# A change to a kernel

A Trainium2 kernel in raw Bass. Each change is traced through the code before it is run; then its result is given, and at the end why.

## The inputs

From the reference program:

~~~python
D_MODEL = 1024
BATCH = 1
SEQ = 512
DEPTH = 2
CHUNK = 64
MEM_LEN = 256
Q_BLOCK = 128
RMS_EPS = 1e-6
NEG_INF = -1e30
FOX_HEAD_DIM = 64
FOX_HEADS = (D_MODEL // 2) // FOX_HEAD_DIM
DIFF_QK_DIM = 64
DIFF_V_DIM = 2 * DIFF_QK_DIM
DIFF_HEADS = (D_MODEL // 2) // DIFF_V_DIM
ATTN_IN_WIDTH = 3 * FOX_HEADS * FOX_HEAD_DIM + FOX_HEADS + DIFF_HEADS * (4 * DIFF_QK_DIM + DIFF_V_DIM)
MLSTM_HEADS = 4
MLSTM_V_DIM = D_MODEL // MLSTM_HEADS
MLSTM_QK_DIM = MLSTM_V_DIM // 2
MLSTM_CONV = 4
MLSTM_IN_WIDTH = 2 * MLSTM_HEADS * MLSTM_QK_DIM + 2 * MLSTM_HEADS * MLSTM_V_DIM + 2 * MLSTM_HEADS
XATTN_HEADS = 4
XATTN_HEAD_DIM = D_MODEL // XATTN_HEADS
D_FF = 256 * math.ceil(8 * D_MODEL / 3 / 256)
FFN_CONV = 3
N_EVEN = (DEPTH + 1) // 2
N_ODD = DEPTH // 2
DEPTH_2 = 1
A_WIDTH = D_MODEL // 2
A_HEAD = 64
A_HEADS = A_WIDTH // A_HEAD
A_DECAY_RANK = 64
A_ICLR_RANK = 64
A_GATE_RANK = 128
GN_EPS = 64e-5
B_WIDTH = D_MODEL // 2
B_BLOCKS = 8
B_BLOCK = B_WIDTH // B_BLOCKS
def setup_inputs(seed=0):
    out = dict(first_inputs(seed))
    for name, value in second_inputs(seed + 1).items():
        if name != "x":
            out[name + "_2"] = value
    return out
def setup_inputs(seed=0):
    import zlib
    import numpy as np
    out = dict(_drawn_inputs(seed))
    spreads = {}
    factors = {'xattn_norm': 8.0,
     'mem_norm': 3.641,
     'diff_lk1': 4.104,
     'diff_lq2': 4.137,
     'mlstm_b_i': 62.53,
     'mlstm_head_norm': 3.059,
     'w2_2': 2.888,
     'a0_2': 3.747,
     'lnx_g_2': 8.0,
     'lnx_b_2': 18.074,
     'b_rgate_2': 26.23,
     'b_igate_2': 6.768,
     'b_rg_2': 8.49,
     'b_re_2': 10.85,
     'g_final_2': 9.606,
     'conv_b_2': 2.695,
     'g_ffn_2': 2.857,
     'b_ada_f_2': 3.122}
    for name, (base, spread) in spreads.items():
        noise = np.random.default_rng([zlib.crc32(name.encode()), seed]).standard_normal(out[name].shape)
        drawn = base * np.exp(spread * noise) if base else spread * noise
        out[name] = __import__('jax').numpy.asarray(drawn.astype(out[name].dtype))
    for name, factor in factors.items():
        out[name] = (out[name] * factor).astype(out[name].dtype)
    return out
~~~

## The kernel

This version passes the check below. Parts that the changes do not touch are left out, as marked.

~~~python
import math
from contextlib import ExitStack
import concourse.bass as bass
import numpy as np
from concourse import mybir
ACT = mybir.ActivationFunctionType
ALU = mybir.AluOpType
AX = mybir.AxisListType
F32 = mybir.dt.float32
F32R = mybir.dt.float32r
I32 = mybir.dt.int32
P = 128
T = 512
D = 1024
KT = D // P
TT = T // P
# ... lines 17 to 26 left out
FOX_PAIRS = 4
DIFF_HEADS = 4
FOX_HEADS = 8
# ... lines 30 to 38 left out
MOE_TILES = EXPERTS + MORE
# ... lines 40 to 72 left out
    def did(self, ins):
        self.n += 1
        return ins.then_inc(self.sem, 1)
    def wait(self):
        self.eng.wait_ge(self.sem, self.base + self.n)
class Core:
# ... lines 79 to 85 left out
        self.mix, self.mix_r = two_names(nc, ctx, "mix", [P, KT, T])
        self.memn = sb("memn", [P, KT, MEM])
        self.square = sb("square", [P, 2, T])
        self.std = sb("std", [P, T])
        self.rstd = sb("rstd", [P, T])
# ... lines 91 to 106 left out
        self.bank = [ctx.enter_context(nc.psum_tensor(f"bank{b}", [P, 512], F32)) for b in range(8)]
# ... lines 108 to 114 left out
    def clear(self, numbers):
        numbers = sorted(numbers)
        first = numbers[0]
        for a, b in zip(numbers, numbers[1:] + [None]):
            if b != a + 1:
                self.nc.gpsimd.sem_clear(range(first, a + 1))
                first = b
# ... lines 122 to 145 left out
class Norm:
    def __init__(self, g, ctx, gain, shift=None, out=None, lo=None):
        nc = g.nc
        self.g, self.gain, self.shift, self.bank = g, gain, shift, g.bank[7]
# ... lines 150 to 163 left out
    def scalar_squares(self, act):
        g = self.g
        for k in range(KT):
            if k >= 2:
                act.wait_ge(self.summed, k - 1)
            g.nc.scalar.activation(g.square[:, k % 2, :], g.x[:, k, :], ACT.Square).then_inc(self.squared, 1)
    def scalar_rest(self, act):
# ... lines 171 to 173 left out
        if self.lo is not None:
            for k in range(KT):
                act.wait_ge(self.scaled, k + 1)
                g.nc.scalar.activation(self.split[k].hi, self.lo[:, k, :], ACT.Copy).then_inc(self.rounded, 1)
# ... lines 178 to 188 left out
    def vector(self, dve):
        g = self.g
        dve.wait_ge(self.std_ready, 1)
        g.nc.vector.reciprocal(g.rstd[:, :], g.std[:, :]).then_inc(self.rstd_ready, 1)
        dve.wait_ge(self.rstd_ready, 1)
        if self.lo is not None:
            for k in range(KT):
                g.nc.vector.scalar_tensor_tensor(self.lo[:, k, :], g.x[:, k, :], self.gain[:, k:k + 1], g.rstd[:, :],
                                                 ALU.mult, ALU.mult).then_inc(self.scaled, 1)
                if k % 2:
                    dve.wait_ge(self.rounded, k)
                    g.nc.vector.tensor_tensor(self.split[k - 1].lo, self.lo[:, k - 1, :], self.split[k - 1].hi,
                                              ALU.subtract).then_inc(self.split_dve, 1)
# ... lines 202 to 205 left out
    def gpsimd(self, pool):
        for k in range(1, KT, 2):
            pool.wait_ge(self.rounded, k + 1)
            self.g.nc.gpsimd.tensor_tensor(self.split[k].lo, self.lo[:, k, :], self.split[k].hi, ALU.subtract).then_inc(self.split_pool, 1)
# ... lines 210 to 233 left out
def stage_setup(g, coming):
    nc = g.nc
    with ExitStack() as ctx:
# ... lines 237 to 274 left out
        def _(act):
            act.wait_ge(mem_in, 16)
            for k in range(KT):
                if k >= 2:
                    act.wait_ge(summed, k - 1)
                nc.scalar.activation(g.square[:, k % 2, 0:MEM], g.memn[:, k, :], ACT.Square).then_inc(squared, 1)
# ... lines 281 to 294 left out
        def _(dve):
# ... lines 296 to 301 left out
            own.did(nc.vector.reciprocal(g.rstd[:, 0:MEM], g.std[:, 0:MEM]))
            own.wait()
            for k in range(KT):
                own.did(nc.vector.tensor_tensor(g.memn[:, k, :], g.memn[:, k, :], g.rstd[:, 0:MEM], ALU.mult))
            dve.wait_ge(dots_exp, 1)
            own.did(nc.vector.scalar_tensor_tensor(g.neg_lam[:, :], lam[:, 1:2], -LAMBDA_INIT, lam[:, 0:1],
                                                   ALU.add, ALU.subtract))
def stage_dense_residual(g, units, coming, src, gate=None, modulation=False):
# ... lines 310 to 312 left out
    with ExitStack() as ctx:
# ... lines 314 to 320 left out
        def steps(eng, step, cut=0):
            def alone(i):
                for b in range(2):
                    step(i, b, 2 * i + b, slice(2 * i + b, 2 * i + b + 1), i < cut or (i == cut and b == 0))
# ... lines 325 to 345 left out
        def _(act):
            if beside:
                beside.scalar(act)
            def step(i, b, k, tile, early):
# ... lines 350 to 352 left out
                nc.scalar.activation(w[b].hi[:, :], units.rows(b, 0, D, 0, D), ACT.Copy).then_inc(w_rounded, 1)
                nc.scalar.activation(s[b].hi[:, :], src[:, tile, :].rearrange("p a n -> p (a n)"), ACT.Copy).then_inc(s_rounded, 1)
# ... lines 355 to 358 left out
        def _(pool):
            def step(i, b, k, tile, early):
                pool.wait_ge(w_rounded, k + 1)
                pool.sem_inc(passed, 1)
                nc.gpsimd.tensor_tensor(w[b].lo[:, :], units.rows(b, 0, D, 0, D), w[b].hi[:, :], ALU.subtract).then_inc(w_split, 1)
                pool.wait_ge(s_rounded, k + 1)
                pool.sem_inc(passed, 1)
                nc.gpsimd.tensor_tensor(s[b].lo[:, :], src[:, tile, :].rearrange("p a n -> p (a n)"), s[b].hi[:, :],
                                        ALU.subtract).then_inc(s_split, 1)
            steps(pool, step)
        @block.tensor
        def _(pe):
            def step(i, b, k, tile, early):
                first = isinstance(i, int) and k == 0
# ... lines 373 to 375 left out
                for m in range(KT):
                    mm = split_products(nc, g.bank[m][:, :], w[b].cut(m * P, (m + 1) * P), Split(s[b].hi[:, :], s[b].lo[:, :]), first, last)
# ... lines 378 to 386 left out
        def _(dve):
            if beside:
                beside.vector(dve)
            for m in range(KT):
                dve.wait_ge(done, m + 1)
                here = g.x[:, m, :]
                if gate is None:
                    nc.vector.tensor_tensor(here, g.bank[m][:, :], here, ALU.add).then_inc(read, 1)
                else:
# ... lines 396 to 402 stand in the diff
NLOG = len(LOGITS)
LOGITS_READ = {bank: n + 1 for n, (bank, _, _) in enumerate(LOGITS)}
PROJECTED = (3, 4, 5)
TURN_EVEN, TURN_ODD, VALUES, V_TURNED, HEAD_MEAN = 0, 1, 0, 1, 7
BLOCKS = (3, 2, 1, 0)
def stage_attention(g, units, coming):
    nc = g.nc
    units.begin()
# ... lines 411 to 417 stand in the diff
    with ExitStack() as ctx:
        sem, sb = g.stage(ctx, "attention")
        proj_done, q_ready, k_ready, vT_ready, vt_done, v_ready = (
            sem(n) for n in ("proj_done", "q_ready", "k_ready", "vT_ready", "vt_done", "v_ready"))
        logits_done, max_done, exp_done, p_ready = (sem(n) for n in ("logits_done", "max_done", "exp_done", "p_ready"))
        turned_done, turned_even, turned_odd = (sem(n) for n in ("turned_done", "turned_even", "turned_odd"))
        values_done, mixed, step = sem("values_done"), sem("mixed"), sem("step")
        gate_done, gate_read, gate_turned, gate_abs, gate_exp, log_ready, sums_done, sums_rounded, forget_ready = (
            sem(n) for n in ("gate_done", "gate_read", "gate_turned", "gate_abs", "gate_exp", "log_ready", "sums_done", "sums_rounded",
                             "forget_ready"))
        constants, masks_ready = sem("constants"), sem("masks_ready")
        head_squared, head_summed, head_std, head_rstd = (sem(n) for n in ("head_squared", "head_summed", "head_std", "head_rstd"))
# ... lines 430 to 438 left out
        sub_gain = sb("sub_gain", [P, 1])
        w_forget = Split(sb("forget_hi", [P, KT * FOX_HEADS], F32R)[:, :], sb("forget_lo", [P, KT * FOX_HEADS], F32R)[:, :])
        z = sb("z", [FOX_HEADS, T])
        gate = [sb(f"gate{j}", [P, TT * FOX_HEADS]) for j in range(5)]
        logs = sb("logs", [P, TT, K])
        later = sb("later", [P, T])
        F_r = sb("forget_sums", [K, T], F32R)
        heads = sb("heads", [K, FOX_HEADS])
        pick = sb("pick", [K, FOX_HEADS, P], F32R)
# ... lines 448 to 452 left out
        def _(sp):
            for u in range(2, UNITS):
                sp.wait_ge(proj_done, 3 * (u - 2) + 3)
                units.load(sp, u // 2, u % 2)
            sp.wait_ge(proj_done, 3 * UNITS)
            first_loads(sp, coming)
        @block.tensor
        def _(pe):
            def project(u, j):
                if j == 0:
                    pe.wait_ge(w_split, u + 1)
                if u > 0:
                    pe.wait_ge(exp_done, NLOG * (u - 1) + LOGITS_READ[PROJECTED[j]])
                for k in range(KT):
                    c = (k * 3 + j) * P
                    mm = split_products(nc, g.bank[PROJECTED[j]][:, :], w[u % 2].cut(c, c + P), xn[k], k == 0, k == KT - 1)
                mm.then_inc(proj_done, 1)
# ... lines 470 to 476 stand in the diff
                        pe.wait_ge(vT_ready, u + 1)
                    for n, (qb, c) in enumerate(one[2]):
                        keys = (qb + 1) * P
                        for bank, m, _ in (one, two):
                            half = slice(m * HALF, (m + 1) * HALF)
                            nc.tensor.matmul(g.bank[bank][:, c:c + keys], qT[half, qb * P:(qb + 1) * P], kT[half, 0:keys],
# ... lines 483 to 489 stand in the diff
                                                  (causal_r if u in FOX_UNITS else chunked_r)[:, :], start=False, stop=True)
                            if n == len(places) - 1:
                                mm.then_inc(logits_done, 1)
            def values(u):
                for turned in (turned_even, turned_odd):
                    pe.wait_ge(turned, groups[u + 1] // 2)
                for kb in range(TT):
                    for m in range(maps[u]):
                        own = slice(m * HALF, (m + 1) * HALF) if u in FOX_UNITS else slice(0, P)
                        mm = nc.tensor.matmul(g.bank[VALUES][own, kb * P:T], v[:, kb, own], probs_T[:, m, kb, kb * P:T],
# ... lines 500 to 506 left out
            def turn(u, m):
                if m == 0:
                    pe.wait_ge(mixed, u)
# ... lines 510 to 518 left out
            def head_mean(u):
                pe.wait_ge(head_squared, heads_before(u) + 1)
                if u + 1 < UNITS:
                    pe.wait_ge(exp_done, NLOG * (u + 1) + LOGITS_READ[HEAD_MEAN])
                nc.tensor.matmul(g.bank[HEAD_MEAN][:, :], g.mean_128[:, :], g.square[:, 0, :], start=True, stop=True)\
                  .then_inc(head_summed, 1)
            norm.tensor(pe)
            pe.wait_ge(forget_split, 1)
            for k in range(KT):
                norm.wait_tile(pe, k)
                mm = split_products(nc, g.bank[6][0:FOX_HEADS, :], w_forget.cut(k * FOX_HEADS, (k + 1) * FOX_HEADS), xn[k],
                                    k == 0, k == KT - 1)
            mm.then_inc(gate_done, 1)
            project(0, 0)
            pe.wait_ge(gate_read, 1)
            for t in range(TT):
                mm = nc.tensor.transpose(g.bank[7][:, t * FOX_HEADS:(t + 1) * FOX_HEADS], z[:, t * P:(t + 1) * P],
# ... lines 536 to 547 stand in the diff
                logits(u)
                if u > 0:
                    values(u - 1)
# ... lines 551 to 557 stand in the diff
                turn(u, 0)
                if more:
                    project(u + 1, 2)
# ... lines 561 to 567 stand in the diff
                units.wait(act, u // 2, u % 2)
                nc.scalar.activation(w[u % 2].hi, whole[u % 2], ACT.Copy).then_inc(w_rounded, 1)
            def read_queries(u):
                act.wait_ge(proj_done, 3 * u + 1)
                nc.scalar.activation(qT[:, :], g.bank[PROJECTED[0]][:, :], ACT.Copy, scale=scale).then_inc(q_ready, 1)
            def read_values(u):
                act.wait_ge(proj_done, 3 * u + 3)
                nc.scalar.activation(vT[:, :], g.bank[PROJECTED[2]][:, :], ACT.Copy).then_inc(vT_ready, 1)
            def exponentials(u):
                for j, (bank, m, places) in enumerate(LOGITS):
                    act.wait_ge(max_done, NLOG * u + j + 1)
                    for qb, c in places:
                        keys, n = (qb + 1) * P, 4 * m + qb
                        e = nc.scalar.activation(probs[:, m, qb, 0:keys], g.bank[bank][:, c:c + keys], ACT.Exp,
                                                 bias=neg_max[:, n:n + 1], accum_out=total[:, n:n + 1])
                    e.then_inc(exp_done, 1)
            def turned(u, m):
                for n, qb in ((0, 3), (2, 1)):
                    act.wait_ge(turned_done, groups[u] + 4 * m + n + 1)
                    nc.scalar.activation(probs_T[:, m, 0:qb + 1, qb * P:(qb + 1) * P],
                                         g.bank[TURN_EVEN][:, 0:(qb + 1) * P].rearrange("p (a b) -> p a b", b=P),
# ... lines 589 to 598 stand in the diff
            norm.scalar_squares(act)
            nc.scalar.activation(w_forget.hi, g.cols("w_forget", KT * FOX_HEADS), ACT.Copy).then_inc(forget_rounded, 1)
            round_weights(0)
            norm.scalar_rest(act)
            for t, t_r in ((g.ident, eye_r), (g.causal, causal_r), (g.chunked, chunked_r)):
                mask = nc.scalar.activation(t_r[:, :], t[:, :], ACT.Copy)
            mask.then_inc(masks_ready, 1)
            read_queries(0)
            act.wait_ge(gate_abs, 1)
            nc.scalar.activation(gate[1][:, :], gate[1][:, :], ACT.Exp, scale=-1.0).then_inc(gate_exp, 1)
            round_weights(1)
            act.wait_ge(sums_done, 1)
            nc.scalar.activation(F_r[:, :], g.bank[2][0:K, :], ACT.Copy).then_inc(sums_rounded, 1)
            read_values(0)
            for u in range(UNITS):
                more = u + 1 < UNITS
                exponentials(u)
                if u > 0:
# ... lines 617 to 623 stand in the diff
                turned(u, 0)
                if more:
                    read_values(u + 1)
# ... lines 627 to 633 stand in the diff
                pool.wait_ge(w_rounded, u + 1)
                pool.sem_inc(passed, 1)
                nc.gpsimd.tensor_tensor(w[u % 2].lo, whole[u % 2], w[u % 2].hi, ALU.subtract).then_inc(w_split, 1)
            nc.gpsimd.memset(later[:, P:T], 1.0).then_inc(constants, 1)
            nc.gpsimd.memset(logs[:, :, :], 0.0).then_inc(constants, 1)
            pool.wait_ge(forget_rounded, 1)
            nc.gpsimd.tensor_tensor(w_forget.lo, g.cols("w_forget", KT * FOX_HEADS), w_forget.hi, ALU.subtract).then_inc(forget_split, 1)
            rest(0)
            norm.gpsimd(pool)
            for u in range(1, UNITS):
                rest(u)
        @block.vector
        def _(dve):
            own = Own(dve, step)
            own.did(nc.vector.tensor_scalar(later[:, 0:P], g.causal_T[:, :], 0.0, None, ALU.is_equal))
            own.did(nc.vector.tensor_reduce(heads[:, :], g.ident[0:K, :].rearrange("p (a b) -> p b a", b=32)[:, 0:FOX_HEADS, :], AX.X, ALU.add))
            own.did(nc.vector.tensor_scalar(sub_gain[:, :], g.col("subln"), 1.0 - LAMBDA_INIT, None, ALU.mult))
            own.wait()
            own.did(nc.vector.tensor_scalar(pick[:, :, :], heads[:, :].unsqueeze(2).broadcast_to([K, FOX_HEADS, P]), -1.0, None, ALU.mult))
            norm.vector(dve)
            dve.wait_ge(gate_done, 1)
            nc.vector.tensor_scalar(z[:, :], g.bank[6][0:FOX_HEADS, :], g.col("fox_bf", rows=FOX_HEADS), None, ALU.add).then_inc(gate_read, 1)
            zt, e = gate[0], gate[1]
            dve.wait_ge(gate_turned, 1)
            own.did(nc.vector.tensor_copy(zt[:, :], g.bank[7][:, 0:TT * FOX_HEADS]))
# ... lines 659 to 661 left out
            dve.wait_ge(gate_exp, 1)
            log1p_half(dve, own, nc, e[:, :], *(t[:, :] for t in gate[2:5]))
            dve.wait_ge(constants, 2)
            by_head = lambda t: t[:, :].rearrange("p (a b) -> p a b", b=FOX_HEADS)
            for part in STARTS:
                nc.vector.scalar_tensor_tensor(logs[:, :, part:part + FOX_HEADS], by_head(gate[4]), -2.0, by_head(zt), ALU.mult, ALU.add)\
                  .then_inc(log_ready, 1)
            def read_keys(u):
                dve.wait_ge(proj_done, 3 * u + 2)
                nc.vector.tensor_copy(kT[:, :], g.bank[PROJECTED[1]][:, :]).then_inc(k_ready, 1)
            def maxima(u):
                for j, (bank, m, places) in enumerate(LOGITS):
                    dve.wait_ge(logits_done, NLOG * u + j + 1)
                    for qb, c in places:
                        keys, n = (qb + 1) * P, 4 * m + qb
                        r = nc.vector.tensor_reduce(neg_max[:, n:n + 1], g.bank[bank][:, c:c + keys], AX.X, ALU.max, negate=True)
                    r.then_inc(max_done, 1)
            def normalise(u):
# ... lines 680 to 682 left out
                if u in FOX_UNITS:
# ... lines 684 to 698 left out
                    nc.vector.tensor_copy(probs_T[:, m, 0:qb + 1, qb * P:(qb + 1) * P],
                                          g.bank[TURN_ODD][:, 0:(qb + 1) * P].rearrange("p (a b) -> p a b", b=P))\
                      .then_inc(turned_odd, 1)
            def head_norm(u):
# ... lines 703 to 709 stand in the diff
                low = slice(first, first + FOX_HEADS)
                nc.vector.tensor_tensor(F_r[low, :], g.bank[2][low, :], F_r[low, :], ALU.subtract).then_inc(forget_ready, 1)
            for u in range(UNITS):
                maxima(u)
                dve.wait_ge(vt_done, u + 1)
                nc.vector.tensor_copy(v[:, :, :], g.bank[V_TURNED][:, :].rearrange("p (a b) -> p a b", b=P)).then_inc(v_ready, 1)
# ... lines 716 to 726 stand in the diff
    HD = D // X_HEADS
    KEY, VALUE, QUERY = range(3)
    scale = HD ** -0.5
    with ExitStack() as ctx:
# ... lines 731 to 737 left out
        turned_done, pT_ready, values_done, mixed = (sem(n) for n in ("turned_done", "pT_ready", "values_done", "mixed"))
# ... lines 739 to 763 left out
        def _(pe):
            def keys_values(i, first=False):
# ... lines 766 to 772 left out
                if not first:
# ... lines 774 to 779 left out
            def queries(i, first=False):
                pe.wait_ge(w_split[QUERY], i + 1)
                for m in range(2):
                    for k in range(KT):
                        c = k * HD + m * P
                        if first and m == 0:
# ... lines 786 to 788 left out
            def step(i, later):
                pe.wait_ge(q_ready, 2 * i + 2)
                pe.wait_ge(k_ready, i + 1)
                pe.wait_ge(mixed, 2 * i + 1)
# ... lines 793 to 799 left out
                if later:
# ... lines 801 to 814 left out
            pe.sem_inc(mixed, 1)
            norm.tensor(pe)
            pe.wait_ge(mem_split, KT)
            keys_values(0, first=True)
            queries(0, first=True)
            heads(pe, step)
        @block.scalar
        def _(act):
            def round_weights(i, s):
                units.wait(act, i, s)
                nc.scalar.activation(w[s].hi, whole[s], ACT.Copy).then_inc(w_rounded[s], 1)
            def read_queries(i):
                for m in range(2):
                    act.wait_ge(proj_done, 4 * i + m + 3)
                    nc.scalar.activation(qT[:, m, :], g.bank[m][:, :], ACT.Copy, scale=scale).then_inc(q_ready, 1)
            def step(i, later):
# ... lines 831 to 843 left out
                for m in range(2):
                    act.wait_ge(values_done, 2 * i + m + 1)
                    nc.scalar.activation(g.mix[:, bass.ds(2 * i + m, 1), :], g.bank[4 + m][:, :], ACT.Copy).then_inc(mixed, 1)
            round_weights(0, KEY)
            for k in range(KT):
                act.wait_ge(mem_scaled, k + 1)
                nc.scalar.activation(mem[k].hi, mem_lo[:, k, :], ACT.Copy).then_inc(mem_rounded, 1)
# ... lines 851 to 859 left out
        def _(pool):
            def rest(i, s):
                pool.wait_ge(w_rounded[s], i + 1)
                pool.sem_inc(passed, 1)
                nc.gpsimd.tensor_tensor(w[s].lo, whole[s], w[s].hi, ALU.subtract).then_inc(w_split[s], 1)
# ... lines 865 to 871 left out
        def _(dve):
            def rest(i):
                dve.wait_ge(w_rounded[QUERY], i + 1)
                nc.vector.tensor_tensor(w[QUERY].lo, whole[QUERY], w[QUERY].hi, ALU.subtract).then_inc(w_split[QUERY], 1)
# ... lines 876 to 878 left out
            def read_values(i):
                dve.wait_ge(proj_done, 4 * i + 2)
                nc.vector.tensor_copy(v[:, :, :], g.bank[3][:, :].rearrange("p (a b) -> p a b", b=HD)).then_inc(v_ready, 1)
# ... lines 882 to 904 left out
            for k in range(KT):
                dve.wait_ge(mem_rounded, k + 1)
                nc.vector.tensor_tensor(mem[k].lo, mem_lo[:, k, :], mem[k].hi, ALU.subtract).then_inc(mem_split, 1)
# ... lines 908 to 912 left out
def stage_ffn_up(g, units, coming, layer, h):
# ... lines 914 to 916 left out
    with ExitStack() as ctx:
# ... lines 918 to 951 left out
        def _(act):
            act.sem_inc(h_done, 1)
            def round_weights(i, s):
                units.wait(act, i, s)
                nc.scalar.activation(w[s].hi, units.rows(s, 0, KT * W, 0, KT * W), ACT.Copy).then_inc(w_rounded, 1)
# ... lines 957 to 975 left out
        def _(pool):
            def rest(i, s):
                pool.wait_ge(w_rounded, 2 * i + s + 1)
                pool.sem_inc(passed, 1)
                nc.gpsimd.tensor_tensor(w[s].lo, units.rows(s, 0, KT * W, 0, KT * W), w[s].hi, ALU.subtract).then_inc(w_split, 1)
# ... lines 981 to 1003 left out
def stage_mlstm(g, units, coming):
# ... lines 1005 to 1008 left out
    with ExitStack() as ctx:
# ... lines 1010 to 1019 left out
        squared, mean_done, std_ready, mixed, step = (sem(n) for n in ("head_squared", "mean_done", "head_std", "mixed", "step"))
# ... lines 1021 to 1120 left out
        def _(act):
            act.sem_inc(mixed, 1)
            def round_weights(i, s):
                units.wait(act, i, s)
                nc.scalar.activation(w[s].hi, whole[s], ACT.Copy).then_inc(w_rounded[s], 1)
            norm.scalar_squares(act)
            nc.scalar.activation(w_gates.hi, g.cols("w_gates", KT * 2 * H), ACT.Copy).then_inc(gate_rounded, 1)
# ... lines 1128 to 1135 left out
            def head(i, later):
# ... lines 1137 to 1143 left out
                act.wait_ge(mixed, 2 * i + 1)
# ... lines 1145 to 1158 left out
                for j in range(2):
                    act.wait_ge(h_ready, 2 * i + j + 2)
                    nc.scalar.activation(sq[:, j, :], h[:, j, :], ACT.Square).then_inc(squared, 1)
# ... lines 1162 to 1167 left out
        def _(pool):
            def rest(i, s):
                pool.wait_ge(w_rounded[s], i + 1)
                pool.sem_inc(passed, 1)
                nc.gpsimd.tensor_tensor(w[s].lo, whole[s], w[s].hi, ALU.subtract).then_inc(w_split[s], 1)
            pool.wait_ge(gate_rounded, 1)
            nc.gpsimd.tensor_tensor(w_gates.lo, g.cols("w_gates", KT * 2 * H), w_gates.hi, ALU.subtract).then_inc(gate_split, 1)
# ... lines 1175 to 1182 left out
        def _(dve):
# ... lines 1184 to 1200 left out
            nc.vector.tensor_tensor(G[:, :], ig[:, :], F, ALU.subtract).then_inc(G_ready, 1)
# ... lines 1202 to 1204 left out
            nc.vector.scalar_tensor_tensor(z, top[:, :], -1.0, F, ALU.mult, ALU.subtract).then_inc(neg_m_ready, 1)
# ... lines 1206 to 1212 left out
            with dve.Fori(0, units.n) as i:
# ... lines 1214 to 1248 left out
                for j in range(2):
                    own.did(nc.vector.scalar_tensor_tensor(h[:, j, :], h[:, j, :], g.col_at("head_norm", 2 * i + j), g.rstd[:, :],
                                                           ALU.mult, ALU.mult))
                    own.wait()
                    nc.vector.tensor_tensor(g.mix[:, bass.ds(2 * i + j, 1), :], h[:, j, :], og[:, j, :], ALU.mult)\
                      .then_inc(mixed, 1)
# ... lines 1255 to 1308 left out
        g, own = self.g, Own(dve, self.step)
# ... lines 1310 to 1335 left out
def stage_recurrent_in(g, rec, units, coming):
# ... lines 1337 to 1339 left out
    with ExitStack() as ctx:
# ... lines 1341 to 1373 left out
        def _(act):
            def round_weights(i, s):
                units.wait(act, i, s)
                nc.scalar.activation(w[s].hi, whole[s], ACT.Copy).then_inc(w_rounded, 1)
# ... lines 1378 to 1380 left out
            for k in range(KT):
                act.wait_ge(norm.xn_ready, k + 1)
                nc.scalar.activation(xn[k].hi, g.xn[:, k, :], ACT.Copy).then_inc(x_rounded, 1)
# ... lines 1384 to 1402 left out
        def _(pool):
            def rest(i, s):
                pool.wait_ge(w_rounded, 2 * i + s + 1)
                pool.sem_inc(passed, 1)
                nc.gpsimd.tensor_tensor(w[s].lo, whole[s], w[s].hi, ALU.subtract).then_inc(w_split, 1)
# ... lines 1408 to 1411 left out
        def _(dve):
            nc.vector.tensor_scalar(rec.keep[:, :], g.cols("mu_rkv", 3 * AT), -1.0, 1.0, ALU.mult, ALU.add).then_inc(keep_ready, 1)
            norm.vector(dve)
            for k in range(KT):
                dve.wait_ge(x_rounded, k + 1)
                nc.vector.tensor_tensor(xn[k].lo, g.xn[:, k, :], xn[k].hi, ALU.subtract).then_inc(x_split, 1)
# ... lines 1418 to 1436 left out
def stage_low_rank(g, rec, units, coming):
# ... lines 1438 to 1440 left out
    RANK = (HALF, HALF, P)
    START = (0, HALF, P)
    with ExitStack() as ctx:
        sem, sb = g.stage(ctx, "low_rank")
        shifted, mixed, used, low_done, low_ready, up_done, up_read = (
            sem(n) for n in ("shifted", "mixed", "used", "low_done", "low_ready", "up_done", "up_read"))
        dx = g.mix
        mixes = sb("mixes", [P, 4, T])
        low = [sb(f"low{j}", [RANK[j], T]) for j in range(3)]
# ... lines 1450 to 1461 left out
        def _(dve):
            nc.vector.tensor_scalar(dx[:, :, 0:1], g.xn[:, :, 0:1], -1.0, None, ALU.mult).then_inc(shifted, 1)
            for k in range(KT):
                nc.vector.tensor_tensor(dx[:, k, 1:T], g.xn[:, k, 0:T - 1], g.xn[:, k, 1:T], ALU.subtract).then_inc(shifted, 1)
            for j in range(3):
                for k in range(KT):
# ... lines 1468 to 1472 left out
                    nc.vector.scalar_tensor_tensor(mixes[:, n % 4, :], dx[:, k, :], g.col("mu_wag", n), g.xn[:, k, :],
                                                   ALU.mult, ALU.add).then_inc(mixed, 1)
        @block.tensor
        def _(pe):
            units.wait(pe, 0, 0)
            units.wait(pe, 0, 1)
            for j in range(3):
                for k in range(KT):
                    pe.wait_ge(mixed, j * KT + k + 1)
# ... lines 1482 to 1491 left out
        def _(act):
            for j, f in enumerate((ACT.Tanh, ACT.Copy, ACT.Sigmoid)):
                act.wait_ge(used, (j + 1) * KT)
                nc.scalar.activation(low[j][:, :], g.bank[j][0:RANK[j], :], f).then_inc(low_ready, 1)
# ... lines 1496 to 1558 left out
def stage_rwkv_prepare(g, rec, rw):
    nc = g.nc
    with ExitStack() as ctx:
# ... lines 1562 to 1599 left out
        def _(act):
            for m in range(AT):
                act.wait_ge(kk_ready, m + 1)
                nc.scalar.activation(sq[:, m, :], kk[:, m, :], ACT.Square).then_inc(squared, 1)
# ... lines 1604 to 1611 left out
def stage_rwkv_chunks(g, rec, rw):
# ... lines 1613 to 1618 left out
    both = [slice(h * HALF, (h + 1) * HALF) for h in range(2)]
    with ExitStack() as ctx:
        sem, sb = g.stage(ctx, "chunks")
        S = [sb(f"S{p}", [P, PAIRS, C]) for p in TWO]
        flat = lambda t: t[:, :, :].rearrange("p a n -> p (a n)")
        places = [slot[:, :] for slot in g.ring.slots] + [flat(g.memn), flat(g.square), g.std[:, :], g.rstd[:, :],
                                                          sb("own", [P, 6 * UNIT])[:, :]]
# ... lines 1626 to 1664 left out
        def _(act):
            with act.Fori(0, ROUNDS) as i:
# ... lines 1667 to 1672 left out
                for p, w in enumerate(chunks):
                    act.wait_ge(w.pairs_done, 4 * i + 3)
                    nc.scalar.activation(w.bk.rearrange("p a b n -> p (a b n)"), g.bank[(2, 7)[p]][:, :], ACT.Copy).then_inc(w.tokens_read, 1)
                    act.wait_ge(w.pairs_done, 4 * i + 4)
                    nc.scalar.activation(w.vs, wide(3), ACT.Copy).then_inc(w.tokens_read, 1)
                for l in range(1, LEVELS):
                    for w in chunks:
                        act.wait_ge(w.w_done, LEVELS * i + l + 1)
                        nc.scalar.activation(w.Wt, wide(w.w_bank), ACT.Copy).then_inc(w.w_ready, 1)
                for p, w in enumerate(chunks):
                    act.wait_ge(w.rhs_done, i + 1)
                    nc.scalar.activation(w.rhs, wide(7), ACT.Copy).then_inc(w.rhs_ready, 1)
                    act.wait_ge(w.u_done, i + 1)
                    nc.scalar.activation(w.U, wide(4), ACT.Copy).then_inc(w.u_ready, 1)
                    act.wait_ge(w.y_done, i + 2)
                    nc.scalar.activation(now(rw.y, i, p), wide((5, 3)[p]), ACT.Copy).then_inc(w.y_ready, 1)
# ... lines 1689 to 1701 left out
        def _(dve):
# ... lines 1703 to 1707 left out
            with dve.Fori(0, ROUNDS) as i:
                for p, w in enumerate(chunks):
                    dve.wait_ge(s_ready, 2 * i + p)
                    nc.vector.tensor_tensor(w.dl, now(rw.L, i, p), now(rec.ell, i, p), ALU.subtract).then_inc(w.diff_ready, 1)
# ... lines 1712 to 1824 left out
def stage_rwkv_finish(g, rec, rw, coming):
    nc = g.nc
    with ExitStack() as ctx:
# ... lines 1828 to 1858 left out
        def _(act):
            for m in range(AT):
                act.wait_ge(centred, m + 1)
                nc.scalar.activation(sq[:, m, :], rw.y[:, m, :], ACT.Square).then_inc(squared, 1)
# ... lines 1863 to 1875 left out
def stage_merge(g, units, coming, merged):
# ... lines 1877 to 1879 left out
    with ExitStack() as ctx:
# ... lines 1881 to 1926 left out
        def _(act):
            act.sem_inc(merged_done, 1)
            def round_weights(i, s):
                units.wait(act, i, s)
                nc.scalar.activation(w[s].hi, whole[s], ACT.Copy).then_inc(w_rounded[s], 1)
# ... lines 1932 to 1941 left out
            for j, (x, halves) in enumerate(inputs):
                nc.scalar.activation(halves.hi, x, ACT.Copy).then_inc(x_rounded, 1)
# ... lines 1944 to 1949 left out
        def _(pool):
            def rest(i, s):
                pool.wait_ge(w_rounded[s], i + 1)
                pool.sem_inc(passed, 1)
                nc.gpsimd.tensor_tensor(w[s].lo, whole[s], w[s].hi, ALU.subtract).then_inc(w_split[s], 1)
# ... lines 1955 to 1962 left out
        def _(dve):
            for j, (x, halves) in enumerate(inputs):
                dve.wait_ge(x_rounded, j + 1)
                nc.vector.tensor_tensor(halves.lo, x, halves.hi, ALU.subtract).then_inc(x_split, 1)
# ... lines 1967 to 1991 left out
def stage_router(g, moe, units):
    nc = g.nc
    LOGITS = GROUPS + EXPERTS
    with ExitStack() as ctx:
# ... lines 1996 to 2002 left out
        top, first, total = sb("top", [P, TT]), sb("first", [P, TT]), sb("total", [P, TT])
# ... lines 2004 to 2011 left out
        both = sb("both", [P, TT, EXPERTS])
        earlier = sb("earlier", [P, P])
# ... lines 2014 to 2019 left out
        place = sb("place", [P, MOE_TILES])
# ... lines 2021 to 2067 left out
        def _(act):
            norm.scalar(act)
            for n in range(2 * TT):
                act.wait_ge(turned, n + 1)
                nc.scalar.activation(rows[:, n // 2, n % 2 * T:(n % 2 + 1) * T], g.bank[2 + n % 4][:, :], ACT.Copy).then_inc(row_read, 1)
# ... lines 2073 to 2077 left out
        def _(dve):
# ... lines 2079 to 2099 left out
            v.tensor_tensor(exps[:, :, :], groups, last(top[:, :], GROUPS), ALU.subtract).then_inc(to_exp, 1)
# ... lines 2101 to 2106 left out
            v.tensor_tensor(second[:, :], best[:, 1, :], best[:, 0, :], ALU.subtract).then_inc(to_exp, 1)
# ... lines 2108 to 2160 left out
class Tile:
# ... lines 2162 to 2245 left out
    def act_out(self, act, n, b, uses):
        act.wait_ge(self.down_done, 2 * n + 1)
        after(act, self.scattered[b], 16 * uses)
        self.g.nc.scalar.activation(self.out[b][:, 0:T], self.g.bank[5][:, :], ACT.Copy).then_inc(self.out_read_act, 1)
# ... lines 2250 to 2263 left out
    def round_weights(self, act, b, h, slot):
        self.g.nc.scalar.activation(self.half(b, h), slot[:, 0:KT // 2 * 2 * FE], ACT.Copy).then_inc(self.w_rounded, 1)
    def round_turned(self, act, n):
        for h in range(2):
            act.wait_ge(self.turned, 2 * n + h + 1)
            self.g.nc.scalar.activation(self.xt_half[h].hi, self.g.bank[h][:, :], ACT.Copy).then_inc(self.xt_rounded, 1)
# ... lines 2270 to 2297 left out
def stage_experts(g, moe, units):
# ... lines 2299 to 2303 left out
    with ExitStack() as ctx:
# ... lines 2305 to 2322 left out
        def _(pool):
# ... lines 2324 to 2326 left out
            def rest(i, u):
# ... lines 2328 to 2330 left out
                nc.gpsimd.tensor_tensor(moe.ring.slots_r[slot][:, 0:HALF_UP], moe.ring.slots[slot][:, 0:HALF_UP], w.half(u % 2, 1),
                                        ALU.subtract).then_inc(w.w_split_pool, 1)
# ... lines 2333 to 2384 left out
        def _(dve):
            def rest(i, u):
                n, slot = IN_FLIGHT * i + u, 2 * (u % IN_FLIGHT)
                dve.wait_ge(w.w_rounded, 2 * n + 1)
                nc.vector.tensor_tensor(moe.ring.slots_r[slot][:, 0:HALF_UP], moe.ring.slots[slot][:, 0:HALF_UP], w.half(u % 2, 0),
                                        ALU.subtract).then_inc(w.w_split_dve, 1)
# ... lines 2391 to 2467 left out
def stage_combine(g, moe):
    nc = g.nc
    with ExitStack() as ctx:
# ... lines 2471 to 2486 left out
        def _(act):
            for t in range(TT):
# ... lines 2489 to 2491 left out
                nc.scalar.activation(out[t % 2][:, :], two[t % 2][:, 0, :], ACT.Copy, scale=moe.weight[:, 0, t:t + 1]).then_inc(weighed, 1)
# ... lines 2493 to 2559 left out
def side(*pieces):
    return np.concatenate([np.asarray(p) for p in pieces], axis=1)
def lay_out(v):
# ... lines 2563 to 2566 left out
    for l in range(2):
        for n in ("mix", "xattn", "mem", "ffn"):
            table.append((f"{n}_norm{l}", as_columns(v[f"{n}_norm"][l])))
        table.append((f"ffn_conv{l}", as_columns(np.concatenate([v["ffn_conv_w"][l].reshape(-1), v["ffn_conv_b"][l]]))))
    w = v["attn_w_in"][0]
    table.append(("w_forget", by_partition(w[:, 1536:1544])))
# ... lines 2573 to 2579 stand in the diff
        q, kv = v["xattn_wq"][l], v["xattn_wkv"][l]
        a[f"w_xattn{l}"] = units_of([[m[:, c + 256 * h:c + 256 * h + 256] for m, c in ((kv, 0), (kv, D), (q, 0))] for h in range(X_HEADS)])
        a[f"w_xattn_out{l}"] = rows_of(v["xattn_wo"][l])
        up = v["ffn_w_up"][l]
        cut = [side(up[:, P * u:P * u + P], up[:, FF + P * u:FF + P * u + P]) for u in range(FT)]
# ... lines 2585 to 2593 left out
def lay_out_mlstm(v, a, table):
# ... lines 2595 to 2599 left out
    table.append(("head_norm", as_columns(v["mlstm_head_norm"][0])))
    a["w_mlstm"] = units_of([[side(w[:, P * h:P * h + P], w[:, 512 + P * h:512 + P * h + P]),
# ... lines 2602 to 2604 left out
def lay_out_second(v, a, table):
# ... lines 2606 to 2619 left out
    ada = side(v["w_ada_2"][0], v["w_ada_f_2"])
# ... lines 2621 to 2623 left out
    first = by_partition(side(v["w1_2"][0], v["a1_2"][0], v["g1_2"][0]))
    lower = lambda m: np.pad(m, ((0, P - m.shape[0]), (0, 0)))
    def diagonal(blocks):
        z = np.zeros((HALF, HALF), blocks.dtype)
        return side(*(np.block([[blocks[2 * m], z], [z, blocks[2 * m + 1]]]) for m in range(AT)))
    second = side(lower(v["w2_2"][0]), lower(v["a2_2"][0]), v["g2_2"][0], diagonal(v["w_rgate_2"][0]), diagonal(v["w_igate_2"][0]))
    a["w_low"] = np.stack([np.pad(first, ((0, 0), (0, second.shape[1] - first.shape[1]))), second])[None]
# ... lines 2631 to 2634 left out
def lay_out_experts(v, a, table):
    table.append(("w_router", by_partition(side(v["w_rg_2"][0], v["w_re_2"][0]))))
# ... lines 2637 to 2642 left out
    up = [side(v["w1e_2"][0][e], v["w3e_2"][0][e]) for e in range(EXPERTS)]
# ... lines 2644 to 2651 left out
def build(nc, A, where, out):
    with ExitStack() as ctx:
# ... lines 2654 to 2657 left out
        stage_dense_residual(g, U["w_attn_out"], U["w_xattn0"], g.mix)
        for layer in range(2):
            if layer == 1:
                stage_mlstm(g, U["w_mlstm"], U["w_mlstm_out"])
                stage_dense_residual(g, U["w_mlstm_out"], U["w_xattn1"], g.mix)
            stage_cross_attention(g, U[f"w_xattn{layer}"], U[f"w_xattn_out{layer}"], layer)
            stage_dense_residual(g, U[f"w_xattn_out{layer}"], U[f"w_up{layer}"], g.mix)
# ... lines 2665 to 2703 left out
~~~

## The check

Each version is built for the chip and then run in the instruction-level simulator with its race detector on. The run must end, and the outputs must be finite and agree with the reference within bounds. A version can fail by a data race, a semaphore race, a deadlock, NaN or inf, wrong values, a read of memory that it has not written, or a refusal by the build. The simulator fills memory that was never written with NaN and refuses most reads of bytes that still belong to an earlier tile.

## Change 1, to the kernel above

~~~diff
--- before.py
+++ after.py
@@ -396,7 +396,7 @@
                     nc.vector.scalar_tensor_tensor(here, g.bank[m][:, :], gate[:, m:m + 1], here, ALU.mult, ALU.add).then_inc(read, 1)
             if beside:
                 beside.end(dve)
-FOX_UNITS = tuple(range(FOX_PAIRS))
+FOX_UNITS = tuple(range(DIFF_HEADS, DIFF_HEADS + FOX_PAIRS))
 UNITS = FOX_PAIRS + DIFF_HEADS
 LOGITS = ((6, 0, ((3, 0),)), (7, 1, ((3, 0),)), (3, 0, ((2, 0), (0, 384))), (4, 1, ((2, 0), (0, 384))),
           (5, 0, ((1, 0),)), (2, 1, ((1, 0),)))
@@ -411,7 +411,8 @@
     scale = HALF ** -0.5
     maps = [2 if u in FOX_UNITS else 1 for u in range(UNITS)]
     groups = [4 * sum(maps[:u]) for u in range(UNITS + 1)]
-    heads_before = lambda u: max(u - FOX_PAIRS, 0)
+    heads_before = lambda u: min(u, DIFF_HEADS)
+    place = lambda u: u - DIFF_HEADS if u in FOX_UNITS else FOX_PAIRS + u
     STARTS = (0, 32, 64, 96)
     K = STARTS[-1] + FOX_HEADS
     ROWS = (slice(0, 32 + FOX_HEADS), slice(HALF, K))
@@ -470,7 +471,7 @@
             def logits(u):
                 pe.wait_ge(q_ready, u + 1)
                 pe.wait_ge(k_ready, u + 1)
-                if u == 0:
+                if u == FOX_UNITS[0]:
                     pe.wait_ge(forget_ready, 2)
                 for one, two in zip(LOGITS[0::2], LOGITS[1::2]):
                     if one[0] == PROJECTED[2]:
@@ -483,7 +484,7 @@
                                              start=True, stop=False)
                         if u in FOX_UNITS:
                             for bank, m, _ in (one, two):
-                                nc.tensor.matmul(g.bank[bank][:, c:c + keys], pick[ROWS[m], 2 * u + m, :], F_r[ROWS[m], 0:keys],
+                                nc.tensor.matmul(g.bank[bank][:, c:c + keys], pick[ROWS[m], 2 * place(u) + m, :], F_r[ROWS[m], 0:keys],
                                                  start=False, stop=False)
                         for bank, m, places in (one, two):
                             mm = nc.tensor.matmul(g.bank[bank][:, c + keys - P:c + keys], eye_r[:, :],
@@ -536,12 +537,12 @@
                                          g.ident[0:FOX_HEADS, 0:FOX_HEADS])
             mm.then_inc(gate_turned, 1)
             project(0, 1)
+            project(0, 2)
             pe.wait_ge(log_ready, len(STARTS))
             for t in range(TT):
                 mm = nc.tensor.matmul(g.bank[2][0:K, t * P:T], logs[:, t, :], later[:, 0:T - t * P], start=(t == 0), stop=(t == TT - 1),
                                       skip_group_check=True)
             mm.then_inc(sums_done, 1)
-            project(0, 2)
             pe.wait_ge(masks_ready, 1)
             for u in range(UNITS):
                 more = u + 1 < UNITS
@@ -551,7 +552,7 @@
                 turn_values(u)
                 if more:
                     project(u + 1, 0)
-                if u > FOX_PAIRS:
+                if u > 0 and u - 1 not in FOX_UNITS:
                     head_mean(u - 1)
                 if more:
                     project(u + 1, 1)
@@ -561,7 +562,6 @@
                 if maps[u] == 2:
                     turn(u, 1)
             values(UNITS - 1)
-            head_mean(UNITS - 1)
         @block.scalar
         def _(act):
             def round_weights(u):
@@ -589,10 +589,10 @@
                                          ACT.Copy).then_inc(turned_even, 1)
             def read_mixed(u):
                 act.wait_ge(values_done, u + 1)
-                nc.scalar.activation(g.mix[:, u, :], g.bank[VALUES][:, :], ACT.Copy).then_inc(mixed, 1)
-                if u >= FOX_PAIRS:
+                nc.scalar.activation(g.mix[:, place(u), :], g.bank[VALUES][:, :], ACT.Copy).then_inc(mixed, 1)
+                if u not in FOX_UNITS:
                     act.wait_ge(mixed, u + 1)
-                    nc.scalar.activation(g.square[:, 0, :], g.mix[:, u, :], ACT.Square).then_inc(head_squared, 1)
+                    nc.scalar.activation(g.square[:, 0, :], g.mix[:, place(u), :], ACT.Square).then_inc(head_squared, 1)
             def head_deviation(u):
                 act.wait_ge(head_summed, heads_before(u) + 1)
                 nc.scalar.activation(g.std[:, :], g.bank[HEAD_MEAN][:, :], ACT.Sqrt, bias=g.eps[:, 0:1]).then_inc(head_std, 1)
@@ -617,7 +617,7 @@
                     read_mixed(u - 1)
                 if more:
                     read_queries(u + 1)
-                if u > FOX_PAIRS:
+                if u > 0 and u - 1 not in FOX_UNITS:
                     head_deviation(u - 1)
                 if u + 2 < UNITS:
                     round_weights(u + 2)
@@ -627,7 +627,6 @@
                 if maps[u] == 2:
                     turned(u, 1)
             read_mixed(UNITS - 1)
-            head_deviation(UNITS - 1)
         @block.gpsimd
         def _(pool):
             def rest(u):
@@ -703,7 +702,7 @@
                 dve.wait_ge(head_std, heads_before(u) + 1)
                 nc.vector.reciprocal(g.rstd[:, :], g.std[:, :]).then_inc(head_rstd, 1)
                 dve.wait_ge(head_rstd, heads_before(u) + 1)
-                own.did(nc.vector.scalar_tensor_tensor(g.mix[:, u, :], g.mix[:, u, :], sub_gain[:, 0:1], g.rstd[:, :], ALU.mult, ALU.mult))
+                own.did(nc.vector.scalar_tensor_tensor(g.mix[:, place(u), :], g.mix[:, place(u), :], sub_gain[:, 0:1], g.rstd[:, :], ALU.mult, ALU.mult))
             read_keys(0)
             dve.wait_ge(sums_rounded, 1)
             for first in STARTS[1::2]:
@@ -716,11 +715,10 @@
                 normalise(u)
                 if u + 1 < UNITS:
                     read_keys(u + 1)
-                if u > FOX_PAIRS:
+                if u > 0 and u - 1 not in FOX_UNITS:
                     head_norm(u - 1)
                 for m in range(maps[u]):
                     turned(u, m)
-            head_norm(UNITS - 1)
 def stage_cross_attention(g, units, coming, layer):
     nc = g.nc
     units.begin()
@@ -2573,7 +2571,7 @@
     table.append(("fox_bf", padded_column(v["attn_fox_bf"][0])))
     table.append(("diff_l", np.concatenate([padded_column(v[n][0]) for n in ("diff_lq1", "diff_lk1", "diff_lq2", "diff_lk2")], 1)))
     table.append(("subln", as_columns(v["diff_subln"][0])))
-    unit = [side(*(w[:, first + c + P * h:first + c + P * h + P] for c in (0, 512, 1024))) for first in (0, 1544) for h in range(4)]
+    unit = [side(*(w[:, first + c + P * h:first + c + P * h + P] for c in (0, 512, 1024))) for first in (1544, 0) for h in range(4)]
     a["w_attn"] = units_of([unit[u:u + 2] for u in range(0, UNITS, 2)])
     a["w_attn_out"] = rows_of(v["attn_w_out"][0])
     for l in range(2):
~~~

### Trace

1. The diff, in order.
 - `FOX_UNITS` becomes (4,5,6,7), so units 0..3 are the differential heads.
 - `heads_before` becomes min(u, 4). `place` is new and maps units 0..3 to 4..7 and units 4..7 to 0..3.
 - The `forget_ready` wait in `logits` moves from u == 0 to u == 4.
 - The `pick` index becomes 2 * place(u) + m.
 - `project(0, 2)` (bank 5) moves ahead of the forget sums (bank 2).
 - `head_mean`, `head_deviation` and `head_norm` run when u > 0 and u - 1 is not a fox unit. The three tail calls are removed.
 - `g.mix` is indexed through `place`.
 - The host swaps the column starts to (1544, 0).

2. Renumbering. Units 0..3 now take weight columns from 1544 and units 4..7 from 0, which matches the new `FOX_UNITS`. `place(4)` = 0 and `place(7)` = 3, so `pick` is indexed 0..7, inside its FOX_HEADS = 8 rows. `place(0)` = 4 and `place(3)` = 7 put the differential outputs in `g.mix` rows 4..7, where `w_attn_out` already expects them. All eight rows are written once by `read_mixed`.

3. `maps` is [1,1,1,1,2,2,2,2] and `groups` is 0,4,8,12,16,24,32,40,48. `values(u)` waits for `groups[u + 1] // 2`: 2 at u = 0, 8 at u = 3, 24 at u = 7. Each map gives two even and two odd turns, so the totals agree.

4. Head counters. `read_mixed(u)` increments `head_squared` for u = 0..3. `head_mean(u)` waits for u + 1, so 1, 2, 3, 4, and is called at trips 1..4. At trip 4, `head_mean(3)` waits for `exp_done` 6*4 + 2 = 26, which `exponentials(4)` supplies before `read_mixed(3)`. `head_deviation(3)` and `head_norm(3)` also run at trip 4. The tail calls concerned unit 7, now a fox unit, so no head is dropped.

5. Could `head_mean` in bank 7 be overwritten by the next unit's logits? `head_mean(u - 1)` is followed by `turn(u, 0)` and then `logits(u + 1)`, which starts with banks 6 and 7. On the scalar queue `head_deviation(u - 1)` precedes `turned(u, 0)`. The slot waits inside `turn` are left out, so that closure is not visible. The call order for a one-map unit is unchanged from old trips 5 and 6.

6. The moved `project(0, 2)`. Inside `project`, j == 2 and u == 0 meet neither wait, and weights were awaited by `project(0, 0)`. It writes bank 5, which no printed earlier step of this stage uses. `proj_done` still counts 1, 2, 3. `read_values(0)` waits for 3, now reached before `sums_done`. No cycle arises: `log_ready` depends on the gate chain, not on `proj_done` 3.

7. The moved `forget_ready` wait. Its obvious purpose is `F_r`, read only by fox units, and at u = 4 it still precedes the first `pick` matmul. Did it also guard anything else? The forget sums sit in bank 2: `nc.tensor.matmul(g.bank[2][0:K, t * P:T], ...)`. Bank 2 is also a logits bank: the last entry of `LOGITS` is `(2, 1, ((1, 0),))`, and every unit writes both maps' banks, differential units included. So bank 2 is reused in `logits(0)`.

8. Readers of the sums in bank 2. The scalar engine does `nc.scalar.activation(F_r[:, :], g.bank[2][0:K, :], ACT.Copy).then_inc(sums_rounded, 1)`. After that the vector engine does, for starts 32 and 96, `nc.vector.tensor_tensor(F_r[low, :], g.bank[2][low, :], F_r[low, :], ALU.subtract).then_inc(forget_ready, 1)`. These vector reads cover partitions 32..39 and 96..103, all 512 columns.

9. What `logits(0)` waits for now. At its head: `q_ready` >= 1 and `k_ready` >= 1. `q_ready` 1 comes from `read_queries(0)`, ahead of the scalar read of bank 2. `k_ready` 1 comes from `read_keys(0)`, which the vector queue issues before `dve.wait_ge(sums_rounded, 1)`. Neither covers the subtractions. `masks_ready` is given earlier still by the scalar engine, and `log_ready` 4 precedes the sums themselves.

10. The third pair, banks 5 and 2, has one more wait: `pe.wait_ge(vT_ready, u + 1)`, that is 1. `read_values(0)` gives it and follows the `F_r` activation on the scalar queue. Does that carry an edge from the vector subtractions? Between the `F_r` copy and `read_values(0)` the scalar engine waits only for `proj_done` 3, a TensorE semaphore. The subtractions hang on the same `sums_rounded`, in parallel with `read_values(0)`. So `vT_ready` = 1 says nothing about `forget_ready`.

11. Might another wait in `logits(0)` close it? The body from its head to the pair-3 matmuls is printed whole: two ready waits, the skipped `forget_ready` wait, the `vT_ready` wait, then matmuls. `vt_done` and the exponential waits belong to later work. `maxima(0)` follows the subtractions on the vector queue, but TensorE needs no `exp_done` until `project(1, ...)`, after `logits(0)`.

12. The overlap by hand. Once the scalar copy ends, the vector engine starts two 512-column PSUM reads in sequence and the scalar engine one 512-column copy of bank 5. TensorE can already have finished pairs 6/7 and 3/4, since `project(0, 2)` no longer stands after the sums. When `vT_ready` arrives, the second subtraction may well still be running or pending. TensorE then writes `g.bank[2][:, 0:256]` on all 128 partitions with `start=True`. The Trainium skill's PSUM page says a TensorE write and a VectorE read in one bank × quadrant must be kept apart by a semaphore and that hardware does not arbitrate. Both quadrants 1 and 3 are shared here. The engines are separate queues, so nothing orders the pair.

13. Other first uses in `logits(0)`: bank 6 was read before `gate_read`; bank 7 was copied into `zt` ahead of `log_ready`; banks 3 and 4 are covered by `q_ready` and `k_ready`; bank 5 by `vT_ready`. Only bank 2 lost its cover.

14. Weighing. The renumbering, counters and layout hold where printed. The moved wait removes the sole edge between the vector subtractions reading bank 2 and the matmuls of `logits(0)` overwriting it. That missing edge exists on every schedule, and a race detector should report it before any wrong forget sum reaches the output. The version is forecast to fail with a data race on PSUM bank 2, with wrong fox-head values as its consequence if the race went unreported.

Verdict before the run: it fails with a data race (chance of passing: 4 in 100).

### Result

The version failed with a data race.

~~~text
PsumBankConflict: PSUM bank conflict (core 0): PE WRITE(bank2) and the earlier DVE READ(bank2) both use PSUM bank 2, partitions 32-63, and nothing orders them: the earlier instruction is DVE instruction #51 and engine PE is only synchronized with DVE instructions through #50.
Prior Instruction I-1771 : DVE TensorTensor wait:S[sums_rounded]>=1 out=[dt.float32r@attention_forget_sums_set+16384:[[512, 8], [1, 512]]] in=[dt.float32@bank2_set+16384:[[512, 8], [1, 512]], dt.float32r@attention_forget_sums_set+16384:[[512, 8], [1, 512]]] op=AluOpType.subtract  update:S[forget_ready]++1
Current Instruction I-336 :  PE Matmult out=[dt.float32@bank2_set:[[512, 128], [1, 256]]] in=[dt.float32@attention_kT_set+32768:[[512, 64], [1, 256]], dt.float32@attention_qT_set+32896:[[512, 64], [1, 128]]] start_tensor_calc=True stop_tensor_calc=False tile_size=(64, 128) tile_position=(64, 0) 
~~~

## Trying a fix

Steps 8 to 14 found this fault: DVE #51 is one of the `F_r` subtractions, on partitions 32-39, and I-336 is the map 1 matmul of `logits(0)` into bank 2. A repair can supply `forget_ready` >= 2 before the third pair at u == 0.

~~~diff
--- before.py
+++ after.py
@@ -477,4 +477,6 @@
                     if one[0] == PROJECTED[2]:
                         pe.wait_ge(vT_ready, u + 1)
+                        if u == 0:
+                            pe.wait_ge(forget_ready, 2)
                     for n, (qb, c) in enumerate(one[2]):
                         keys = (qb + 1) * P
~~~

Both subtractions increment `forget_ready`, so 2 means that both reads of bank 2 have ended before its first logits matmul. They need only `sums_rounded`, whose sums precede `logits(0)` on TensorE, so no cycle arises, and the first four banks still go ahead of the wait. The wait at u == 4 stays and no count changes. The remaining risk is a hidden dependence on unit order in the left-out lines of `turn` or `normalise`. Chance of passing: 88 in 100.

The patched version passed the check.

The patched version passed, which bears out the cause in the simulator; it was not run on a chip. The patch cures the fault. The wait stands ahead of bank 5's matmuls of the third pair too, though only bank 2 needs it. A wait at the head of `logits(0)` would hold all pairs. "They need only `sums_rounded`" leaves out `read_keys(0)`, ahead of them on the vector queue. No run bore out the guessed risk in `turn` and `normalise`.

## Why change 1 failed

The rule that decides the case is the one on the Trainium skill's PSUM page: a TensorE write and a VectorE read in one bank × quadrant need a semaphore between them. Before the change, `forget_ready` >= 2 at the head of `logits(0)` was that semaphore, besides guarding `F_r`.

A chip is exposed to the same conflict. The page says that the hardware does not arbitrate and that colliding reads return wrong data. A late subtraction would also read logits instead of sums. Not run on a chip.

The trace in hindsight. Steps 7 to 12 decided it, above all step 10: `vT_ready` "says nothing about `forget_ready`".

The recount agrees with `exp_done` 26, the `values` waits of 2, 8 and 24, and the 256 columns.

Step 5 rested on left-out lines in `turn` for bank 7. The patched version keeps that order of `head_mean` and passes, which settles the doubt for the simulator only. The renumbering in steps 2 to 4 also stands unchanged in the patched version. The wrong fox values of step 14 were not seen, because the run stopped at the conflict.

To carry over. When a semaphore wait is moved later because its obvious consumer moved, list every PSUM bank and quadrant that the instructions behind that semaphore read or write. Then check that each access by the waiting engine to the same bank and quadrant that now comes before the moved wait is still ordered after them, directly or through other waits.
